# A change to a kernel

A Trainium2 kernel in Tile. Each change is traced through the code before it is run; then its result is given, and at the end why.

## The inputs

From the reference program:

~~~python
D_MODEL = 1024
BATCH = 1
SEQ = 512
DEPTH = 2
GRID_W = 64
CTX_LEN = 256
N_EVEN = (DEPTH + 1) // 2
N_ODD = DEPTH // 2
HEAD_DIM = 64
ATT_HEADS = D_MODEL // (2 * HEAD_DIM)
KV_HEADS = ATT_HEADS // 4
Q_DIM = ATT_HEADS * HEAD_DIM
KV_DIM = KV_HEADS * HEAD_DIM
ATT_COLS = Q_DIM + 2 * KV_DIM
WINDOW = 128
BLOCK = 128
SPAN = BLOCK + 2 * WINDOW
AXIS_DIM = HEAD_DIM // 2
ROPE_BASE = 10000.0
RWKV_N = 64
RWKV_HEADS = D_MODEL // (2 * RWKV_N)
RWKV_DIM = RWKV_HEADS * RWKV_N
DECAY_LORA = 64
ICLR_LORA = 64
GATE_LORA = 128
RWKV_COLS = 3 * RWKV_DIM + DECAY_LORA + ICLR_LORA + GATE_LORA
RWKV_SPLITS = [RWKV_DIM, 2 * RWKV_DIM, 3 * RWKV_DIM,
               3 * RWKV_DIM + DECAY_LORA, 3 * RWKV_DIM + DECAY_LORA + ICLR_LORA]
IN_COLS = ATT_COLS + RWKV_COLS
FOURIER_GROUPS = 4
D_FF = 4 * D_MODEL
N_MOD = 6
NORM_EPS = 1e-6
GN_EPS = 64e-5
NEG_INF = -1e30
kernel_name = "hybrid_swa_rwkv7_fnet_dit"
_drawn_inputs = setup_inputs
def setup_inputs(seed: int = 0) -> dict:
    key = jax.random.key(seed)
    ks = iter(jax.random.split(key, 40))
    nrm = lambda shape, s: jax.random.normal(next(ks), shape, jnp.float32) * s
    uni = lambda shape: jax.random.uniform(next(ks), shape, jnp.float32, 0.0, 0.6)
    D = D_MODEL
    return {
        "x": nrm((BATCH, SEQ, D), 1.0),
        "c": nrm((BATCH, D), 1.0),
        "ctx": nrm((BATCH, CTX_LEN, D), 1.0),
        "c_ctx": nrm((D,), 1.0),
        "ada_w": nrm((DEPTH, D, N_MOD * D), 0.5 * D ** -0.5),
        "ada_b": nrm((DEPTH, N_MOD * D), 0.01),
        "norm1_g": 1.0 + nrm((DEPTH, D), 0.02),
        "norm2_g": 1.0 + nrm((DEPTH, D), 0.02),
        "mix_w_in": nrm((N_EVEN, D, IN_COLS), D ** -0.5),
        "mix_w_out": nrm((N_EVEN, Q_DIM + RWKV_DIM, D), (Q_DIM + RWKV_DIM) ** -0.5),
        "attn_sink": nrm((N_EVEN, ATT_HEADS), 0.5),
        "shift_mu_prev": uni((N_EVEN, RWKV_COLS)),
        "shift_mu_next": uni((N_EVEN, RWKV_COLS)),
        "decay_w0": nrm((N_EVEN, 2, RWKV_DIM), 0.5),
        "decay_w2": nrm((N_EVEN, 2, DECAY_LORA, RWKV_DIM), 0.1),
        "iclr_a0": nrm((N_EVEN, 2, RWKV_DIM), 0.5),
        "iclr_a2": nrm((N_EVEN, 2, ICLR_LORA, RWKV_DIM), 0.1),
        "gate_g2": nrm((N_EVEN, GATE_LORA, RWKV_DIM), GATE_LORA ** -0.5),
        "key_kk": 0.85 + nrm((N_EVEN, RWKV_DIM), 0.05),
        "key_ka": 1.0 + nrm((N_EVEN, RWKV_DIM), 0.05),
        "bonus_rk": nrm((N_EVEN, RWKV_HEADS, RWKV_N), 0.1),
        "lnx_g": 1.0 + nrm((N_EVEN, RWKV_DIM), 0.02),
        "lnx_b": nrm((N_EVEN, RWKV_DIM), 0.01),
        "fourier_w_out": nrm((N_ODD, D, D), D ** -0.5),
        "mlp_w1": nrm((DEPTH, D, D_FF), D ** -0.5),
        "mlp_w2": nrm((DEPTH, D_FF, D), D_FF ** -0.5),
        "final_g": 1.0 + nrm((D,), 0.02),
    }
def setup_inputs(seed=0):
    import zlib
    import numpy as np
    out = dict(_drawn_inputs(seed))
    spreads = {}
    factors = {'ctx': 3.378,
     'norm1_g': 8.0,
     'norm2_g': 18.454,
     'attn_sink': 8.0,
     'decay_w2': 4.517,
     'key_kk': 200.0,
     'key_ka': 55.536,
     'lnx_g': 200.0,
     'lnx_b': 200.0,
     'final_g': 21.271,
     'decay_w0': 7.11,
     'iclr_a0': 6.245,
     'fourier_w_out': 4.443}
    for name, (base, spread) in spreads.items():
        noise = np.random.default_rng([zlib.crc32(name.encode()), seed]).standard_normal(out[name].shape)
        drawn = base * np.exp(spread * noise) if base else spread * noise
        out[name] = __import__('jax').numpy.asarray(drawn.astype(out[name].dtype))
    for name, factor in factors.items():
        out[name] = (out[name] * factor).astype(out[name].dtype)
    return out
~~~

## The kernel

This version passes the check below. Parts that the changes do not touch are left out, as marked.

~~~python
import numpy as np
import concourse.bass as bass
import concourse.tile as tile
from concourse import mybir
F32 = mybir.dt.float32
F32R = mybir.dt.float32r
AF = mybir.ActivationFunctionType
ALU = mybir.AluOpType
AX = mybir.AxisListType
PSUM = bass.MemoryType.PSUM
DRAM = bass.MemoryType.DRAM
D, T, C = 1024, 512, 256
# ... lines 13 to 28 left out
NV = _vec_layout()
def V(t, name, i=None, n=1):
    a, b = _VEC[name]
    if i is None:
        return t[:, a:b]
    return t[:, a + i : a + i + n]
# ... lines 35 to 46 left out
def _consts():
# ... lines 48 to 53 left out
    blk = np.kron(np.eye(2), np.ones((64, 64)))
# ... lines 55 to 77 left out
    inv = np.float32(10000.0) ** (-np.arange(0, 32, 2, dtype=np.float32) / np.float32(32))
# ... lines 79 to 82 left out
    for pp in range(128):
# ... lines 84 to 104 left out
def host(inp):
# ... lines 106 to 111 left out
    vec = np.zeros((128, NV), np.float32)
# ... lines 113 to 148 left out
    tiles = [win[:, rw + o : rw + o + 128] for o in order]
# ... lines 150 to 153 left out
    rows = [np.concatenate([wo[64 * j : 64 * j + 64], wo[256 + 64 * j : 320 + 64 * j]]) for j in range(4)]
# ... lines 155 to 170 left out
def body(tc, I, out):
# ... lines 172 to 175 left out
    const = es.enter_context(tc.tile_pool(name="const", bufs=1))
# ... lines 177 to 182 left out
    def pst(tag, shape=(128, 512), name="ps"):
        p = ps.tile(list(shape), F32, tag=tag, bufs=PSB[tag], name=name)
        for _ in range(WARM.get((PH[0], tag), 0)):
            a = p[:]
            pe.matmul(bass.AP(tensor=a.tensor, offset=a.offset, ap=[a.ap[0], [1, 512]]), identr, identr.unsqueeze(1).to_broadcast([128, 4, 128]), start=True, stop=True)
        return p
    vec = const.tile([128, NV], F32, name="vec")
# ... lines 190 to 193 left out
    def K(name):
        a, b = _CST[name]
        return cst[:, a:b]
# ... lines 197 to 227 left out
        dve.tensor_tensor(sT[:, :, w], sg_[:, 8 * w : 8 * w + 8], V(vec, "cc", 8 * w, 8), ALU.mult)
# ... lines 229 to 294 left out
        act.activation(hi, t, AF.Identity, bias=b)
# ... lines 296 to 309 left out
    def ada_bg(upto):
        while ada_state["i"] < upto:
            i = ada_state["i"]
            col = adv[:, i : i + 1]
            for u in range(2):
                if i < NPA:
                    st = cpg("ada")
                    nc.sync.dma_start(st, I["adaB"][i][:, 512 * u : 512 * u + 512])
                else:
                    st = loadh(I["adaB"][i][:, 512 * u : 512 * u + 512])
                su = sB[:, 512 * u : 512 * u + 512]
                if i < NPA:
                    pool.tensor_tensor(st, st, su, ALU.mult)
                    act.activation(st, st, AF.Identity, accum_out=ad2[:, i, u : u + 1])
                else:
                    dve.tensor_tensor_reduce(st, st, su, 1.0, col if u else V(vec, "adb", i), ALU.mult, ALU.add, col)
            ada_state["i"] += 1
            if i == NPA - 1:
                pool.tensor_tensor(adv[:, :NPA], ad2[:, :, 0], ad2[:, :, 1], ALU.add)
                pool.tensor_tensor(adv[:, :NPA], adv[:, :NPA], V(vec, "adb", 0, NPA), ALU.add)
# ... lines 330 to 338 left out
    def sub(t, base, dims):
        a = t[:]
        return bass.AP(tensor=a.tensor, offset=a.offset + base, ap=[a.ap[0]] + dims)
# ... lines 342 to 362 left out
        row = h2("op", name="row")
# ... lines 364 to 415 left out
        act.activation(h, h, AF.Identity, scale=AB0[:, j, 3:4], bias=AB0[:, j, 1:2])
# ... lines 417 to 433 left out
    P = p1.enter_context(tc.tile_pool(name="P", bufs=1, reuse_waits="tile"))
    def z3(name="z3", dt=F32, shape=(128, TC)):
        return P.tile(list(shape), dt, tag="z3", bufs=5, name=name)
    def p4(shape, name="p4", dt=F32):
        return P.tile(list(shape), dt, tag="p4", bufs=2, name=name)
    def cpg(name, shape=(128, 512)):
        return P.tile(list(shape), F32, tag="cp", bufs=5, name=name)
    def inproj(m, ctx=True):
        if m < GRP:
            return gl_[m], gctx(m)
        phase(f'proj{m}')
        w = split_w(load(I["win"][m]))
        pl = pst("mm")
        for k in range(8):
            with after(("lora", m - LT, k) if ("lora", m - LT, k) in NI else None):
                mm3(pl, w, k, hx[k], k == 0, k == 7)
        pc = None
        if ctx:
            pc = pst("ch" if m < 14 else "mm")
            for k in range(8):
                mm3(pc[:, :C], w, k, hc[k], k == 0, k == 7)
        return pl, pc
    def shifted(m, z, pl, pc=None):
        ctx = pc is not None
# ... lines 458 to 464 left out
    def spill(kind, hp, z, w0=0):
# ... lines 466 to 472 left out
    def key(hp, pl, pc):
        phase(f"key{hp}")
        k = shifted(1 + hp, z3("k"), pl, pc)
        spill("k", hp, k)
        kr = z3("kr")
        act.activation(kr, k, AF.Copy, scale=V(vec, "kkk", hp))
        sq = z3("sq")
        act.activation(sq, kr, AF.Square)
        pn = pst("iv")
        for i in range(6):
            pe.matmul(pn[:, 2 * i : 2 * i + 2], sq[:, 128 * i : 128 * i + 128], K("hind"), start=True, stop=True)
        ns = P.tile([128, 12], F32, tag="ns", bufs=2, name="ns")
        dve.tensor_scalar(ns, pn[:, 0:12], 1e-12, None, ALU.add)
        nr = P.tile([128, 12], F32, tag="nr", bufs=2, name="nr")
        pool.tensor_tensor(nr, ns, pw.to_broadcast([128, 12]), ALU.pow)
        for off, n in ((0, C), (C, T)):
            pb = pst(KPB)
            for i in range(n // 128):
                q = (off // 128 + i) * 2
                for hh in range(2):
                    pe.matmul(pb[64 * hh : 64 * hh + 64, 128 * i : 128 * i + 128], nr[:, q + hh : q + hh + 1].to_broadcast([128, 64]), ident, start=True, stop=True)
            dve.tensor_tensor(kr[:, off : off + n], kr[:, off : off + n], pb[:, :n], ALU.mult)
        spill("kk", hp, kr)
# ... lines 496 to 498 left out
    def lowrank(pl, pc):
# ... lines 500 to 541 left out
    def prep(i):
        phase(f"prep{i}")
        o = Ops()
        o.GQ, o.PR, o.wc = [[], []], [[], []], []
        lat = i >= 2
        for d in range(2):
# ... lines 548 to 553 left out
            if d == 0:
                dve.tensor_tensor_scan(out=Lf, data0=K("scan"), data1=thf, initial=0.0, op0=ALU.mult, op1=ALU.add)
            else:
                dve.tensor_tensor_scan(out=Lf[:, ::-1], data0=K("scan"), data1=thf[:, ::-1], initial=0.0, op0=ALU.mult, op1=ALU.add)
            W = th
            act.activation(W, L, AF.Exp, scale=-KAPPA)
            iW = L
            act.activation(iW, L, AF.Exp, scale=KAPPA)
            wc = P.tile([128, 4, 2], F32, tag="wc", bufs=8, name="wc")
# ... lines 563 to 565 left out
            for c in range(2):
                cs = slice(64 * c, 64 * c + 64)
                if lat:
                    p_ = h2(OPT[i], shape=(128, 4, 128), name="pr")
                else:
                    if c == 0:
                        p2 = h2("ed", shape=(128, 2, 4, 64), name="pr")
# ... lines 573 to 582 left out
                o.PR[d].append(p_)
            qa = W
            dve.scalar_tensor_tensor(qa, ta, 1.0, kk, ALU.add, ALU.mult)
            for hp in range(4):
                act.activation(ta[:, hp, :], ta[:, hp, :], AF.Identity, scale=kac[:, 4 + hp : 5 + hp], bias=kac[:, hp : hp + 1])
            pool.tensor_tensor(ta, ta, k, ALU.mult)
            g_, q_ = (0, 64) if d == 0 else (64, 0)
            for c in range(2):
                cs = slice(64 * c, 64 * c + 64)
# ... lines 592 to 595 left out
        o.wcs = P.tile([128, 2, 2, 4], F32, tag="wcs", bufs=4, name="wcs")
        for d in range(2):
            src = o.wc[d].rearrange("p h c -> p c h")
            pool.tensor_copy(o.wcs[:, :, d, :], src if d == 0 else src[:, ::-1, :])
        return o
    def chunkmats(i, o):
        phase(f"EB{i}")
        lat = i >= 2
        wd = 128 if lat else 64
        o.AB = [sB.rearrange("p (c h e t) -> p c h e t", c=2, h=4, e=2) if (i, d) == (3, 1) else P.tile([128, 2, 4, 2, 64], F32, tag="ab", bufs=7, name="ab") for d in range(2)]
        o.ED, o.NAT = [{}, {}], [{}, {}]
        for j in range(2):
            for d in range(2):
                c = j if d == 0 else 1 - j
                if lat:
                    ed = h2("sg", shape=(128, 4, 2, 64), name="ed")
                for hh in range(2):
                    rows = slice(64 * hh, 64 * hh + 64)
                    p = pst("rk", (128, 4, 128))
                    for hp in range(4):
                        pe.matmul(p[:, hp, :wd], o.GQ[d][c][rows, hp, :], o.PR[d][c][rows, hp, :wd], start=True, stop=True)
                    mk = K("mAB")[:, 64 * d : 64 * d + 64].unsqueeze(1).to_broadcast([128, 4, 64])
                    dve.tensor_tensor(o.AB[d][:, c, :, hh, :], p[:, :, 0:64], mk, ALU.mult)
                    if lat:
                        mk = K("mED")[:, 64 * d : 64 * d + 64].unsqueeze(1).to_broadcast([128, 4, 64])
                        dve.tensor_tensor(ed[:, :, hh, :], p[:, :, 64:128], mk, ALU.mult)
                if lat:
                    nc.sync.dma_start(edd[i - 2, d, c], ed)
    edd = dr.tile([4, 2, 2, 128, 4, 2, 64], F32, name="edd")
    def load_ed(i, o):
        for j in range(2):
            for d in range(2):
                c = j if d == 0 else 1 - j
                o.ED[d][c] = h2("ed", shape=(128, 4, 2, 64), name="edl")
                nc.sync.dma_start(o.ED[d][c], edd[i - 2, d, c])
    def naturals(i, o):
        phase(f"nat{i}")
        for j in range(2):
            for d in range(2):
                c = j if d == 0 else 1 - j
                if i == 5 and j == 1:
                    continue
                gq = o.GQ[d][c]
                for hp in range(4):
                    act.activation(gq[:, hp, :], gq[:, hp, :], AF.Copy, scale=o.wc[d][:, hp, c : c + 1])
                nat = gq.rearrange("p h t -> p (h t)")
                p = pst("rk")
                for hp in range(4):
                    pe.transpose(p[:, 128 * hp : 128 * hp + 128], gq[:, hp, :], ident)
                act.copy(nat, p)
                o.NAT[d][c] = nat
    I2 = ()
    Rt = P.tile([128, 1024], F32, name="Rt")
    pool.memset(Rt, 0.0)
    pool.memset(sub(Rt, 0, [[33, 32]]), 1.0)
    def inverse(i, o):
        phase(f"inv{i}")
        ABf = [o.AB[d].rearrange("p c h e t -> p (c h e) t") for d in range(2)]
        if i in I2:
            M, Mb, tt = h2("E", name="Minv"), h2("E", name="Mb"), sB
        else:
            Mp, tt = p4((128, 1024), "Minv"), p4((128, 1024), "Mt")
            M, Mb = Mp[:, 0:512], Mp[:, 512:1024]
        Mt = tt
        Dg = dr.tile([2, 2, 16, 1024], F32, tag="Dg", bufs=2, name="Dg")
        rows = lambda u, d: slice(64 * u + 32 * d, 64 * u + 32 * d + 32)
        for d in (1, 0):
# ... lines 663 to 666 left out
            for u in range(2):
                if d:
                    nc.sync.dma_start(Mt[rows(u, d), :], Df)
                else:
                    nc.sync.dma_start(M[rows(u, d), :], Df[:, 0:512])
            if d == 0:
                nc.sync.dma_start(Mt[rows(1, 0), 0:496], Df[:, 528:1024])
        def part(t, r, o, dims):
            a = t[r, o : o + 1]
            return bass.AP(tensor=a.tensor, offset=a.offset, ap=[a.ap[0]] + dims)
        by_row, by_col = [[32, 16], [1, 16]], [[1, 16], [32, 16]]
        for u in range(2):
            r = rows(u, 1)
            act.copy(part(M, r, 0, by_row), part(Mt, r, 528 * u, by_col))
            act.copy(part(M, r, 16, by_row), part(Mt, r, 512, by_col))
        act.copy(part(M, rows(1, 0), 0, by_row), part(Mt, rows(1, 0), 0, by_row))
# ... lines 683 to 703 stand in the diff
        act.copy(Yh[up], Rl[up, :, 8:16])
        act.copy(Yb[lo_], Rl[lo_, :, 0:16])
        act.copy(Yb[up], Rl[lo_, :, 0:16])
        act.copy(R[lo_, 512:1024].rearrange("p (i t) -> p i t", t=32)[:, :, 16:32], Rl[up, :, 0:16])
        for step in range(2):
# ... lines 709 to 716 stand in the diff
        act.copy(R3[0:64, 0:16, 24:32], oh[64:128])
        RT = tt
        act.copy(RT[0:64].rearrange("p (i t) -> p i t", t=32), R[0:64].rearrange("p (i t) -> p t i", t=32))
        D2 = dr.tile([2, 2, 16, 32, 32], F32, tag="D2", bufs=2, name="D2")
        D3 = dr.tile([2, 16, 32, 32], F32, tag="D3", bufs=2, name="D3")
        nc.sync.dma_start(D2[0].rearrange("b p i t -> (b p) (i t)"), R[0:32, :])
        nc.sync.dma_start(D3[1].rearrange("p i t -> p (i t)"), R[48:64, :])
        nc.sync.dma_start(D2[1].rearrange("b p i t -> (b p) (i t)"), RT[32:64, :])
        nc.sync.dma_start(D3[0].rearrange("p i t -> p (i t)"), RT[0:16, :])
        Xs = Fm = P.tile([128, 16, 32], F32, tag="Xs", bufs=1, name="Xs")
# ... lines 727 to 734 left out
            pe.matmul(p[96:128, s, :], ABf[0][64:96, s, 32:64], Xs[64:96, s, :], start=True, stop=True)
            pe.matmul(p[0:32, s, :], ABf[1][32:64, s, 0:32], Xs[32:64, s, :], start=True, stop=True)
        act.copy(Fm[96:128], p[96:128])
        dve.tensor_copy(Fm[0:32], p[0:32])
        p = pst("iv", (128, 16, 32))
        for s in range(16):
            pe.matmul(p[64:96, s, :], Fm[96:128, s, :], ABf[0][96:128, s, 32:64], start=True, stop=True)
            pe.matmul(p[32:64, s, :], Fm[0:32, s, :], ABf[1][0:32, s, 0:32], start=True, stop=True)
# ... lines 743 to 751 stand in the diff
        cc = (j, 1 - j)
        last = i == 5 and j == 1
        S = SS["S"]
        Gr = (slice(0, 64), slice(64, 128))
# ... lines 756 to 773 stand in the diff
        pu = pst("ch", (128, 4, 2, 64))
        for hp in range(4):
            for hh in range(2):
                for d in range(2):
                    pe.matmul(pu[Qr[d], hp, hh, :], o.AB[d][Qr[d], cc[d], hp, hh, :], zs[Qr[d], hp, hh, :], start=True, stop=True)
        puf = pu.rearrange("p a b t -> p (a b t)")
        act.activation(vu[0][Qr[0], :], puf[Qr[0], :], AF.Copy, scale=-1.0)
# ... lines 781 to 816 stand in the diff
                    y[w] = h2("op", shape=(128, 4, 128), name="y")
                ysl = y[w][:, :, 64 * cc[d] : 64 * cc[d] + 64]
                if i >= 4:
                    dve.tensor_tensor(ysl, ysl, py[:, d], ALU.add)
                else:
                    act.copy(ysl, py[:, d])
        SS["S"] = Sn
    vtd = dr.tile([6, 128, 512], F32, name="vtd")
    def vproj(hp, pl, pc):
        phase(f"vproj{hp}")
        v = shifted(5 + hp, z3("v"), pl, pc)
        spill("v", hp, v)
        vt = z3("vt", shape=(128, 6, 128))
        for u0, n in ((0, 4), (4, 2)):
            p = pst(VPS[u0 // 4], (128, 4, 128))
            for u in range(n):
                pe.transpose(p[:, u, :], v[:, 128 * (u0 + u) : 128 * (u0 + u) + 128], ident)
            act.copy(vt[:, u0 : u0 + n, :], p[:, :n, :])
        nc.sync.dma_start(vtd[:, :, 128 * hp : 128 * hp + 128].rearrange("w t c -> t w c"), vt)
    def rproj(hp, pl):
        phase("rproj")
        spill("r", hp, shifted(9 + hp, z3("r", shape=(128, T)), pl), 2)
# ... lines 839 to 841 left out
    def rope(zq, writes):
        p = pst("mm")
        pe.matmul(p, K("perm"), zq, start=True, stop=True)
# ... lines 845 to 850 left out
    def rope_tables():
        csn.extend((stp(name="cos"), stp(name="sin")))
        nc.sync.dma_start(csn[0], I["cst"][:, _CST["cos"][0] : _CST["cos"][1]])
        nc.sync.dma_start(csn[1], I["cst"][:, _CST["sin"][0] : _CST["sin"][1]])
    kvd = dr.tile([2, 128, TC], F32, name="kvd")
    def attk(pl, pc):
        phase("attk")
        kz, kc, kl = h2("sg", name="kz"), h2("sg", shape=(128, C), name="kc"), h2("sg", name="kl")
        act.copy(kz, pl)
        act.copy(kc, pc[:, :C])
        rope(kz, [(kl, slice(0, T))])
        nc.sync.dma_start(kvd[0, :, 0:C], kc)
        nc.sync.dma_start(kvd[0, :, C:TC], kl)
    def attv(pl, pc):
        phase("attv")
        vc, vl = h2("sg", shape=(128, C), name="vc"), h2("sg", name="vl")
        act.copy(vc, pc[:, :C])
        act.copy(vl, pl)
        nc.sync.dma_start(kvd[1, :, 0:C], vc)
        nc.sync.dma_start(kvd[1, :, C:TC], vl)
    def attkv():
        phase("attkv")
        kc, kl = h2("sg", shape=(128, C), name="kc"), h2("sg", name="kl")
        vc, vl = h2("sg", shape=(128, C), name="vc"), h2("sg", name="vl")
        for n, (c, l) in enumerate(((kc, kl), (vc, vl))):
            nc.sync.dma_start(c, kvd[n, :, 0:C])
            nc.sync.dma_start(l, kvd[n, :, C:TC])
        for kv in range(2):
            a, b = (0, 64) if kv == 0 else (64, 0)
            kst, k2 = z3("kst", F32R), z3("k2", F32R)
            for kf, o, n in ((kc, 0, C), (kl, C, T)):
                sl = slice(o, o + n)
                act.copy(kst[a : a + 64, sl], kf[a : a + 64, :])
                dve.tensor_tensor(kst[b : b + 64, sl], kf[a : a + 64, :], kst[a : a + 64, sl], ALU.subtract)
                act.copy(k2[a : a + 64, sl], kf[a : a + 64, :])
            pool.memset(k2[b : b + 64, :].bitcast(F32), 0.0)
            pool.memset(k2[b : b + 1, :].bitcast(F32), 1.0)
            pool.memset(k2[b + 32 : b + 33, :].bitcast(F32), 1.0)
            Kst.append(kst)
            K2.append(k2)
        vn = z3("Vn", shape=(128, 6, 128))
        for g in range(2):
            p = pst("mm", (128, 4, 128))
            n = 4 if g == 0 else 2
            for u in range(n):
                q = 4 * g + u
                vz = vc[:, 128 * q : 128 * q + 128] if q < 2 else vl[:, 128 * q - C : 128 * q - C + 128]
                pe.transpose(p[:, u, :], vz, ident)
            act.copy(vn[:, 4 * g : 4 * g + n, :], p[:, :n, :])
        Vn.append(vn)
    qd = dr.tile([4, 128, 4, 128], F32, name="qd")
    def qproj(j, pl):
        phase("attq")
        qz = z3("qz", shape=(128, T))
        act.copy(qz, pl)
        qr = z3("qr", shape=(128, T))
        rope(qz, [(qr, slice(0, T))])
        nc.sync.dma_start(qd[:, :, j, :].rearrange("b p q -> p b q"), qr.rearrange("p (b q) -> p b q", b=4))
    zgd = dr.tile([4, 128, 128], F32, name="zgd")
    def gproj(pl):
        phase("gate")
        zg = shifted(13, z3("zg", shape=(128, T)), pl)
        act.activation(zg, zg, AF.Tanh, scale=0.5)
        dve.tensor_scalar(zg, zg, 0.5, 0.5, ALU.mult, ALU.add)
        nc.sync.dma_start(zgd.rearrange("w p t -> p w t"), zg.rearrange("p (w t) -> p w t", t=128))
    mS = mSr.bitcast(F32)
    att = []
    at = {}
    def span(b):
        return max(b - 1, 0), min(b + 1, 3)
    def attn1(b):
        phase("attn1")
# ... lines 923 to 930 left out
        for kv in range(2):
            a, o = (0, 64) if kv == 0 else (64, 0)
# ... lines 933 to 935 left out
            dve.tensor_tensor(q2[a : a + 64, :], qb[a : a + 64, :], qs[a : a + 64, :], ALU.subtract)
# ... lines 937 to 939 left out
        mx = P.tile([128, 8, 2], F32, tag="mx", bufs=2, name="mx")
        for kv in range(2):
            a = 64 * kv
            for j in range(4):
                h = 4 * kv + j
                js = slice(128 * j, 128 * j + 128)
                sl, sc = pst("mm"), pst("mm")
                ks = slice(C + 128 * t0, C + 128 * t0 + nk)
                pe.matmul(sl[:, :nk], Qst[kv][:, js], Kst[kv][:, ks], start=True, stop=False)
                pe.matmul(sl[:, :nk], Q2[kv][:, js], K2[kv][:, ks], start=False, stop=True)
                pe.matmul(sc[:, :C], Qst[kv][:, js], Kst[kv][:, 0:C], start=True, stop=False)
                pe.matmul(sc[:, :C], Q2[kv][:, js], K2[kv][:, 0:C], start=False, stop=True)
# ... lines 952 to 954 left out
        m1 = P.tile([128, 8], F32, tag="m1", bufs=2, name="m1")
        dve.tensor_reduce(m1, mx, AX.X, ALU.max)
        nm = P.tile([128, 8], F32, tag="nm", bufs=2, name="nm")
        dve.tensor_tensor(nm, m1, sink8, ALU.max)
        esk = P.tile([128, 8], F32, tag="esk", bufs=2, name="esk")
        dve.tensor_tensor(esk, sink8, nm, ALU.subtract)
        act.activation(esk, esk, AF.Exp, scale=0.125)
        dve.tensor_scalar(nm, nm, -1.0, None, ALU.mult)
        pt = pst("mm")
        pe.transpose(pt[0:8, 0:128], nm, ident)
        mh = P.tile([8, 128], F32R, tag="mh", bufs=1, name="mh")
        ml = P.tile([8, 128], F32R, tag="ml", bufs=1, name="ml")
        act.copy(mh, pt[0:8, 0:128])
        dve.tensor_tensor(ml, pt[0:8, 0:128], mh, ALU.subtract)
        for kv in range(2):
            o = 64 if kv == 0 else 0
            for part, mt in ((0, mh), (32, ml)):
                pool.dma_start(Q2[kv][o + part : o + part + 1, :].rearrange("p (j q) -> p j q", j=4), mt[4 * kv : 4 * kv + 4, :])
        at[b] = (Qst, Q2, esk)
    def attn2(b):
        phase("attn2")
        Qst, Q2, esk = at.pop(b)
        t0, t1 = span(b)
        po = pst("mm")
# ... lines 979 to 981 left out
        for i, (kt, eg) in enumerate(zip(keyt, edge)):
            pts = []
            for kv in range(2):
                p = pst("mm")
                pe.matmul(p, Kst[kv][:, kt : kt + 128], Qst[kv], start=True, stop=False)
                pe.matmul(p, K2[kv][:, kt : kt + 128], Q2[kv], start=False, stop=not eg)
                if eg:
                    ng = mSr[:, 256 * (2 - eg) : 256 * (2 - eg) + 128].unsqueeze(1).to_broadcast([128, 4, 128])
                    pe.matmul(p, identr, ng, start=False, stop=True)
                pT = stp(name="pT")
                act.activation(pT, p, AF.Exp, scale=0.125)
                pts.append(pT)
                if accs[kv] is None:
                    accs[kv] = pT
            for kv in range(2):
                pe.matmul(po[64 * kv : 64 * kv + 64, :], Vn[0][:, kt // 128, 64 * kv : 64 * kv + 64], pts[kv], start=(i == 0), stop=(i == len(keyt) - 1))
                if i:
                    pool.tensor_tensor(accs[kv], accs[kv], pts[kv], ALU.add)
        pd = pst("mm")
        for kv in range(2):
            for j in range(4):
                h = 4 * kv + j
                pe.matmul(pd[:, h : h + 1], accs[kv][:, 128 * j : 128 * j + 128], ones1, start=True, stop=True)
        den = P.tile([128, 8], F32, tag="den", bufs=2, name="den")
        dve.tensor_tensor(den, pd[:, 0:8], esk, ALU.add)
        dve.reciprocal(den, den)
        pb = pst("mm")
        for j in range(4):
            for kv in range(2):
                h = 4 * kv + j
                pe.matmul(pb[64 * kv : 64 * kv + 64, 128 * j : 128 * j + 128], den[:, h : h + 1].to_broadcast([128, 64]), ident, start=True, stop=True)
        rb = stp(name="rb")
        act.copy(rb, pb)
        for j in range(4):
# ... lines 1016 to 1028 stand in the diff
        hi, lo = hq("mhi"), hq("mlo")
        act.copy(hi, src)
        dve.tensor_tensor(lo, src, hi, ALU.subtract)
        return hi, lo
    def outhalf(m, half, ins):
        w = split_w([loadh(I["wout"][m][:, 512 * half : 512 * half + 512])])
        p = pst("mm")
        for k in range(4):
# ... lines 1037 to 1040 left out
    def outA(ms):
        phase("outprojA")
        if not ah:
            ah.extend(halves(att[j]) for j in range(4))
        for m in ms:
            xo = h2("sg", name="xo")
            nc.sync.dma_start(xo, I["xT"][m])
            p = outhalf(m, 0, ah)
            dve.scalar_tensor_tensor(xo, p, adv[:, m : m + 1], xo, ALU.mult, ALU.add)
            x1_.append(xo)
    rws = []
    g2 = []
    def read(w):
        phase("read")
# ... lines 1055 to 1060 left out
        bon = cpg("bon", (128, 4, 128))
        nc.sync.dma_start(bon, bond[w - 2])
        pcn = pst("rk", (128, 4, 128))
        pe.matmul(pcn.rearrange("p h t -> p (h t)"), K("cent"), y[w].rearrange("p h t -> p (h t)"), start=True, stop=True)
        yc = y[w]
        act.copy(yc, pcn)
        y2 = cpg("y2", (128, 4, 128))
        act.activation(y2, pcn, AF.Square)
        pvv = pst("ch")
        for hp in range(4):
            pe.matmul(pvv[:, 2 * hp : 2 * hp + 2], y2[:, hp, :], K("hind"), start=True, stop=True)
        vs = P.tile([128, 8], F32, tag="vs", bufs=2, name="vs")
        dve.tensor_scalar(vs, pvv[:, 0:8], 1.0 / 64, 64e-5, ALU.mult, ALU.add)
        vr = P.tile([128, 8], F32, tag="vr", bufs=2, name="vr")
        pool.tensor_tensor(vr, vs, pw.to_broadcast([128, 8]), ALU.pow)
        pbv = pst("rk", (128, 4, 128))
        for hp in range(4):
            for hh in range(2):
                pe.matmul(pbv[64 * hh : 64 * hh + 64, hp, :], vr[:, 2 * hp + hh : 2 * hp + hh + 1].to_broadcast([128, 64]), ident, start=True, stop=True)
        p = pst("ch", (128, 4, 128))
# ... lines 1081 to 1175 stand in the diff
    def later_A(i, sc, g):
        dve.scalar_tensor_tensor(AM[:, i, :], adv[:, sc : sc + 8], 1.0, V(vec, g), ALU.add, ALU.mult)
    US = []
    SQ = {}
    SQP = []
    def squares(x, k):
        sq = SQP[0].tile([128, 512], F32, tag="sqa" if k == 0 else "sq", bufs=1 if k == 0 else 2, name="sq") if SQP else h2("E", name="sq")
        act.activation(sq, x, AF.Square)
# ... lines 1184 to 1189 left out
    def scaled(x, ai, k):
        a = AM[:, ai, k : k + 1]
        hi, lo = hq("uhi"), hq("ulo")
        act.activation(hi, x, AF.Copy, scale=a)
        dve.scalar_tensor_tensor(lo, x, a, hi, ALU.mult, ALU.subtract)
# ... lines 1195 to 1197 left out
    x1 = []
    for m in range(8):
        p = outhalf(m, 1, rws)
        dve.scalar_tensor_tensor(x1_[m], p, adv[:, m : m + 1], x1_[m], ALU.mult, ALU.add)
        x1.append(x1_[m])
        scaled(x1[m], 0, m)
    p1.close()
# ... lines 1205 to 1210 stand in the diff
        return Q.tile(list(shape), dt, tag="zq", bufs=34, name=name)
    def tq(name, shape=(128, 512)):
        return h2("E", shape=shape, name=name)
    NG = 3
    PF = 3
    AXE = 1
    IA = (None, "p1", "p2")
    IB = 2
    def mlp(l, xs, ai, sh, gt, nxt):
# ... lines 1220 to 1222 left out
        rb = norm_rows(Q, SQ, T, "rk")
        gs = []
        for f in range(NG):
            st = load(I["w1"][l, f])
            pr = [tq("wb") for u in range(2)]
            for u in range(2):
                b = adv[:, sh + 4 * u : sh + 4 * u + 4].unsqueeze(2).to_broadcast([128, 4, 128])
                pool.tensor_tensor(pr[u].rearrange("p (k c) -> p k c", k=4), st[u].rearrange("p (k c) -> p k c", k=4), b, ALU.mult)
            w = split_w(st)
            p = pst("ch" if f < 2 else "iv")
# ... lines 1233 to 1235 left out
            pool.tensor_tensor(pr[0], pr[0], pr[1], ALU.add)
            for n in (256, 128):
                pool.tensor_tensor(pr[0][:, 0:n], pr[0][:, 0:n], pr[0][:, n : 2 * n], ALU.add)
            pb = pst("rk")
            pe.matmul(pb[:, 0:1], pr[0][:, 0:128], ones1, start=True, stop=True)
            wb = Q.tile([128, 1], F32, tag="wbs", bufs=NG, name="wbs")
# ... lines 1242 to 1244 left out
        for k in range(8):
            hi, lo = hq("hhi"), hq("hlo")
            mod_split(Q, xs[k], rb, AM[:, ai, k : k + 1], adv[:, sh + k : sh + k + 1], hi, lo, T)
            hs.append((hi, lo))
        phase(f'mlp{l}')
        for half in range(2):
            zs = []
            for f in range(16):
                if l == 0:
                    ada_bg(24 + max(0, 32 * half + f - 3) * 56 // 60)
                r = tq("r")
                if half == 0 and f < NG:
                    dve.tensor_tensor(r, gs[f][0], rb, ALU.mult)
                    act.activation(r, r, AF.Relu, bias=gs[f][1])
                else:
                    w = split_w(load(I["w1"][l, 16 * half + f]))
                    p = pst("mm")
# ... lines 1262 to 1268 left out
                dve.tensor_tensor(lo, s, hi, ALU.subtract)
                zs.append((hi, lo))
            nx = []
            for m in range(8):
                if l == 1 and half == 1 and m == 6:
                    ws = [wk for kh in range(2) for wk in split_w(load(I["w2"][l, half, 7, kh]), True)]
                if l == 1 and half == 1 and m == 7:
                    return last(ws, zs, xs[m], adv[:, gt + m : gt + m + 1])
                p = pst("mm")
                for kh in range(2):
                    if l == 0:
                        ada_bg(24 + (32 * half + 13 + 2 * m + kh) * 56 // 60)
                    w = split_w(load(I["w2"][l, half, m, kh]))
                    for k in range(8):
                        mm3(p, w, k, zs[8 * kh + k], kh == 0 and k == 0, kh == 1 and k == 7)
# ... lines 1284 to 1291 left out
    def pre_fourier(x, m):
        if m == 0:
            later_A(1, 40, "n1g1")
            cst_st = Q.tile([128, 512], F32, name="cs")
# ... lines 1296 to 1298 left out
            dve.tensor_tensor(cslo, cst_st, cshi, ALU.subtract)
            fou["cs"] = cshi, cslo
            fou["B"] = []
            for gp in range(2):
                p = pst("ch", (128, 2, 256))
                for gi in range(2):
                    for k in range(2):
                        c = 32 + 4 * gp + 2 * gi + k
                        pe.matmul(p[:, gi, :], adv[:, c : c + 1].to_broadcast([128, 128]), cst_st[:, 256 * k : 256 * k + 256], start=k == 0, stop=k == 1)
# ... lines 1308 to 1311 left out
        if 1 <= m <= 4:
# ... lines 1313 to 1315 left out
            dve.tensor_tensor(lo, st, hi, ALU.subtract)
# ... lines 1317 to 1320 left out
    def fw_load(m):
# ... lines 1322 to 1324 left out
        dve.scalar_tensor_tensor(wb, st[0], K("onez"), st[1], ALU.mult, ALU.subtract)
        return wa, wb
    def fw_split(m):
        r = []
        for st in fou["w", m]:
            hi, lo = zq("fwhi"), zq("fwlo")
            act.copy(hi, st)
            dve.tensor_tensor(lo, st, hi, ALU.subtract)
# ... lines 1333 to 1337 left out
    rs = norm_rows(Q, SQ, T, "rk", bcast=False)
# ... lines 1339 to 1341 left out
    AB = {}
    for gp in range(2):
        for t in range(4):
            p = pst(("mm", "mm", "mm", "ch", "ch", "iv", "mm", "mm")[4 * gp + t], (128, 2, 256))
            with after("p1" if 4 * gp + t >= IB else None):
                for gi in range(2):
                    g = 2 * gp + gi
                    for k in range(2):
                        hi, lo = hs[2 * g + k]
                        sl = slice(128 * t, 128 * t + 128)
                        ch, cl = cshi[:, 256 * k : 256 * k + 256], cslo[:, 256 * k : 256 * k + 256]
# ... lines 1353 to 1369 left out
    for g in range(4):
        pp = pst("mm"), pst("mm")
# ... lines 1372 to 1410 left out
    for m in range(8):
# ... lines 1412 to 1415 left out
        pq, pp = pst("mm"), pst("mm")
# ... lines 1417 to 1440 left out
        act.activation(y, x, AF.Copy, scale=V(vec, "fg", m))
        ys.append(y)
    def last(ws, zs, x, gt):
        phase('final')
        acc = SQ.pop("a")
        for t0, n in PARTS:
# ... lines 1447 to 1463 left out
            pr = pst("rk")
# ... lines 1465 to 1492 left out
    I = {k: nc.dram_tensor(k + "_in", a.shape, F32, kind="ExternalInput").ap() for k, a in arrays.items()}
# ... lines 1494 to 1499 left out
~~~

## The check

Each version is built for the chip and then run in the instruction-level simulator with its race detector on. The run must end, and the outputs must be finite and agree with the reference within bounds. A version can fail by a data race, a semaphore race, a deadlock, NaN or inf, wrong values, a read of memory that it has not written, or a refusal by the build. The simulator fills memory that was never written with NaN and refuses most reads of bytes that still belong to an earlier tile. Tile gives a tile its slot at its first write; tiles of one tag take their slots in the order in which the code first writes them, while other ready work may be reordered; a deadlock over slots is found when the kernel is built.

## Change 1, to the kernel above

~~~diff
--- before.py
+++ after.py
@@ -683,21 +683,30 @@
         R = Rt
         dve.tensor_scalar(sub(R, 1, [[66, 8]]), sub(M, 1, [[66, 8]]), -1.0, None, ALU.mult)
         pp = P.tile([128, 128], F32, tag="pp", bufs=1, name="pp")
-        for m in (2, 4, 8):
+        for step in range(2):
+            for k in range(2):
+                a = sub(M, 2 + k, [[132, 4], [32, 2], [0, 2]]) if step == 0 else sub(R, k, [[132, 4], [32, 2], [0, 2]])
+                b = sub(R, 66 + 32 * k, [[132, 4], [0, 2], [1, 2]]) if step == 0 else sub(pp, 2 * k, [[4, 4], [0, 2], [1, 2]])
+                dve.tensor_tensor(sub(tt, 16 * k, [[4, 4], [2, 2], [1, 2]]), a, b, ALU.mult)
+            if step == 0:
+                dve.scalar_tensor_tensor(pp[:, 0:16], tt[:, 0:16], -1.0, tt[:, 16:32], ALU.mult, ALU.subtract)
+            else:
+                dve.tensor_tensor(sub(R, 2, [[132, 4], [32, 2], [1, 2]]), sub(tt, 0, [[4, 4], [2, 2], [1, 2]]), sub(tt, 16, [[4, 4], [2, 2], [1, 2]]), ALU.add)
+        for m in (4, 8):
             n, s = 8 // m, 66 * m
             for step in range(2):
                 if step == 0:
-                    a, b, sb_, rb_ = (M, m), (R, 33 * m), s, 32
+                    a, b, sb_, rb_, cb_ = (M, m), (R, 33 * m), s, 32, 1
                 else:
-                    a, b, sb_, rb_ = (R, 0), (pp, 0), m * m, m
+                    a, b, sb_, rb_, cb_ = (R, 0), (pp, 0), m * m, 1, m
                 for w in range(n):
                     dve.tensor_tensor(sub(tt, m * m * m * w, [[m * m, m], [m, m], [1, m]]), sub(a[0], a[1] + s * w, [[32, m], [0, m], [1, m]]),
-                                      sub(b[0], b[1] + sb_ * w, [[0, m], [1, m], [rb_, m]]), ALU.mult)
-                out_ = sub(pp, 0, [[m * m, n], [m, m], [1, m]]) if step == 0 else sub(R, m, [[s, n], [32, m], [1, m]])
+                                      sub(b[0], b[1] + sb_ * w, [[0, m], [cb_, m], [rb_, m]]), ALU.mult)
+                out_ = sub(pp, 0, [[m * m, n], [1, m], [m, m]]) if step == 0 else sub(R, m, [[s, n], [32, m], [1, m]])
                 dve.tensor_reduce(out_, sub(tt, 0, [[m * m * m, n], [m * m, m], [m, m], [1, m]]), AX.X, ALU.add, negate=step == 0)
         lo_, up = slice(0, 64), slice(64, 128)
         Rl = R[:, 0:512].rearrange("p (i t) -> p i t", t=32)
-        Yh = Mb[:, 256:384].rearrange("p (i t) -> p i t", t=8)
+        Yh = Mb[:, 256:384].rearrange("p (t i) -> p i t", t=8)
         Yb = Mb[:, 0:256].rearrange("p (i t) -> p i t", t=16)
         oh = Mb[:, 384:512].rearrange("p (i t) -> p i t", t=8)
         act.copy(Yh[lo_], Rl[up, :, 0:8])
@@ -709,8 +718,8 @@
             ma, a0, a1 = (M, 16, 32) if step == 0 else (Mb, 0, 16)
             for r0 in (0, 8):
                 dve.tensor_tensor(sub(tt, 0, [[128, 8], [16, 8], [1, 16]]), sub(ma, a0 + a1 * r0, [[a1, 8], [0, 8], [1, 16]]),
-                                  sub(Mb, 256, [[0, 8], [1, 8], [8, 16]]) if step == 0 else sub(pp, 0, [[0, 8], [1, 8], [8, 16]]), ALU.mult)
-                dve.tensor_reduce(sub(pp, 8 * r0, [[8, 8], [1, 8]]) if step == 0 else sub(Mb, 384 + 8 * r0, [[8, 8], [1, 8]]),
+                                  sub(Mb, 256, [[0, 8], [16, 8], [1, 16]]) if step == 0 else sub(pp, 0, [[0, 8], [16, 8], [1, 16]]), ALU.mult)
+                dve.tensor_reduce(sub(pp, r0, [[1, 8], [16, 8]]) if step == 0 else sub(Mb, 384 + 8 * r0, [[8, 8], [1, 8]]),
                                   sub(tt, 0, [[128, 8], [16, 8], [1, 16]]), AX.X, ALU.add, negate=step == 0)
         R3 = R.rearrange("p (i t) -> p i t", t=32)
         dve.tensor_copy(R3[0:64, 0:16, 16:24], oh[0:64])
@@ -743,9 +752,7 @@
         act.activation(ABf[0][64:96, :, 32:64], p[64:96], AF.Copy, scale=-1.0)
         dve.tensor_scalar(ABf[1][32:64, :, 0:32], p[32:64], -1.0, None, ALU.mult)
     SS = {"S": None, "i": 0}
-    Sbd = [P.tile([128, 2, 4, 128], F32, name=f"Sbd{i}") for i in range(2)]
-    for t in Sbd:
-        pool.memset(t, 0.0)
+    St = [P.tile([128, 2, 4, 64], F32, name=f"St{i}") for i in range(2)]
     y = {}
     def chain_step(i, j, o):
         phase(f"chain{i}")
@@ -756,18 +763,18 @@
         Qr = (slice(64, 128), slice(0, 64))
         vu = [cpg("vu") for d in range(2)]
         for d in range(2):
-            pool.memset(vu[d][Qr[d], :], 0.0)
             nc.sync.dma_start(vu[d][Gr[d], :], vtd[HW[i][d], 64 * cc[d] : 64 * cc[d] + 64, :])
         hcol = lambda hp, hh: slice(128 * hp + 64 * hh, 128 * hp + 64 * hh + 64)
         pz = pst("ch", (128, 4, 2, 64))
         for hp in range(4):
             for hh in range(2):
                 for d in range(2):
-                    pe.matmul(pz[Qr[d], hp, hh, :], o.AB[d][:, cc[d], hp, hh, :], vu[d][:, hcol(hp, hh)], start=hp + hh == 0, stop=S is None and hp + hh == 4)
+                    pe.matmul(pz[Qr[d], hp, hh, :], o.AB[d][Gr[d], cc[d], hp, hh, :], vu[d][Gr[d], hcol(hp, hh)], start=hp + hh == 0, stop=S is None and hp + hh == 4)
         if S is not None:
             for hp in range(4):
-                for d in range(2):
-                    pe.matmul(pz[Qr[d], hp], o.PR[d][cc[d]][:, hp, 0:64], S[:, d, hp], start=False, stop=hp == 3)
+                for hh in range(2):
+                    for d in range(2):
+                        pe.matmul(pz[Qr[d], hp, hh, :], o.PR[d][cc[d]][Gr[hh], hp, 0:64], S[Gr[hh], d, hp, :], start=False, stop=hp + hh == 4)
         zs = cpg("zs", (128, 4, 2, 64))
         act.copy(zs[:, 0:2], pz[:, 0:2])
         dve.tensor_copy(zs[:, 2:4], pz[:, 2:4])
@@ -781,36 +788,30 @@
         dve.tensor_scalar(vu[1][Qr[1], :], puf[Qr[1], :], -1.0, None, ALU.mult)
         Sn = None
         if not last:
-            Sn = Sbd[SS["i"] % 2]
+            Sn = St[SS["i"] % 2]
             SS["i"] += 1
             psn = pst("ch", (128, 2, 4, 64))
             for hp in range(4):
                 for d in range(2):
                     for hh in range(2):
-                        rows = slice(64 * hh, 64 * hh + 64)
-                        pe.matmul(psn[rows, d, hp, :], o.NAT[d][cc[d]][:, hcol(hp, hh)], vu[d][:, hcol(hp, hh)], start=True, stop=True)
+                        pe.matmul(psn[Gr[hh], d, hp, :], o.NAT[d][cc[d]][:, hcol(hp, hh)], vu[d][:, hcol(hp, hh)], start=True, stop=True)
             f8 = lambda t: t.rearrange("p d h t -> p (d h) t")
-            if S is not None:
+            if S is None:
+                act.copy(f8(Sn), f8(psn))
+            else:
                 tm = P.tile([128, 8, 64], F32, tag="tm", bufs=1, name="tm")
-                for hh in range(2):
-                    rows = slice(64 * hh, 64 * hh + 64)
-                    pool.tensor_tensor(tm[rows], f8(S)[rows, :, rows], o.wcs[rows, j].rearrange("p d h -> p (d h)").unsqueeze(2).to_broadcast([64, 8, 64]), ALU.mult)
-            for hh in range(2):
-                rows = slice(64 * hh, 64 * hh + 64)
-                if S is None:
-                    act.copy(f8(Sn)[rows, :, rows], f8(psn)[rows])
-                else:
-                    dve.tensor_tensor(f8(Sn)[rows, :, rows], f8(psn)[rows], tm[rows], ALU.add)
+                pool.tensor_tensor(tm, f8(S), o.wcs[:, j].rearrange("p d h -> p (d h)").unsqueeze(2).to_broadcast([128, 8, 64]), ALU.mult)
+                dve.tensor_tensor(f8(Sn), f8(psn), tm, ALU.add)
         if i >= 2:
             py = pst("ch", (128, 2, 4, 64))
             for hp in range(4):
                 for d in range(2):
                     for hh in range(2):
-                        rows = slice(64 * hh, 64 * hh + 64)
-                        pe.matmul(py[rows, d, hp, :], S[:, d, hp, rows], o.PR[d][cc[d]][:, hp, 64:128], start=True, stop=False)
+                        pe.matmul(py[Gr[hh], d, hp, :], vu[d][:, hcol(hp, hh)], o.ED[d][cc[d]][:, hp, hh, :], start=hp + d == 0, stop=False)
+            for hp in range(4):
+                for d in range(2):
                     for hh in range(2):
-                        rows = slice(64 * hh, 64 * hh + 64)
-                        pe.matmul(py[rows, d, hp, :], vu[d][:, hcol(hp, hh)], o.ED[d][cc[d]][:, hp, hh, :], start=False, stop=True)
+                        pe.matmul(py[Gr[hh], d, hp, :], S[Gr[hh], d, hp, :], o.PR[d][cc[d]][Gr[hh], hp, 64:128], start=False, stop=hp + d == 4)
             for d in range(2):
                 w = HW[i][d]
                 if w not in y:
@@ -1016,13 +1017,16 @@
             js = slice(128 * j, 128 * j + 128)
             dve.tensor_tensor(att[j][:, 128 * b : 128 * b + 128], po[:, js], rb[:, js], ALU.mult)
     bond = dr.tile([4, 128, 4, 128], F32, name="bond")
+    blkr = P.tile([128, 4, 128], F32, name="blkr")
+    for hp in range(4):
+        act.activation(blkr[:, hp, :], K("blk"), AF.Copy, scale=V(vec, "rk", hp))
     def bonus(w):
         phase("bonus")
         k, v, r = (page(kd, w, stp) for kd in ("k", "v", "r"))
+        dve.tensor_tensor(r, r, k, ALU.mult)
+        p = pst("mm", (128, 4, 128))
         for hp in range(4):
-            dve.scalar_tensor_tensor(r[:, hp, :], r[:, hp, :], V(vec, "rk", hp), k[:, hp, :], ALU.mult, ALU.mult)
-        p = pst("mm", (128, 4, 128))
-        pe.matmul(p.rearrange("p h t -> p (h t)"), K("blk"), r.rearrange("p h t -> p (h t)"), start=True, stop=True)
+            pe.matmul(p[:, hp, :], blkr[:, hp, :], r[:, hp, :], start=True, stop=True)
         dve.tensor_tensor(v, v, p, ALU.mult)
         nc.sync.dma_start(bond[w - 2], v)
     def halves(src):
@@ -1081,95 +1085,64 @@
         for hp in range(4):
             pe.matmul(p[:, hp, :], g2[0][:, 128 * hp : 128 * hp + 128], zg, start=True, stop=True)
         for hp in range(4):
-            dve.scalar_tensor_tensor(yc[:, hp, :], yc[:, hp, :], V(vec, "lng", hp), pbv[:, hp, :], ALU.mult, ALU.mult)
-            dve.scalar_tensor_tensor(yc[:, hp, :], yc[:, hp, :], V(vec, "lnb", hp), bon[:, hp, :], ALU.add, ALU.add)
+            act.activation(bon[:, hp, :], bon[:, hp, :], AF.Identity, bias=V(vec, "lnb", hp))
+        dve.tensor_tensor(yc, yc, pbv, ALU.mult)
+        for hp in range(4):
+            dve.scalar_tensor_tensor(yc[:, hp, :], yc[:, hp, :], V(vec, "lng", hp), bon[:, hp, :], ALU.mult, ALU.add)
         dve.tensor_tensor(yc, yc, p, ALU.mult)
         sl = slice(128 * (w - 2), 128 * (w - 1))
         for hp in range(4):
             act.copy(rws[hp][0][:, sl], yc[:, hp, :])
             dve.tensor_tensor(rws[hp][1][:, sl], yc[:, hp, :], rws[hp][0][:, sl], ALU.subtract)
-    late = []
     LT = 2
-    S0 = 0
     KPB = 'rk'
     VPS = ('ch', 'ch')
     ADM = {m: 2 for m in [5, 6, 7, 8, 9, 10, 11, 12, 16, 17, 18, 19]}
-    def tile_(m, post, ctx=True):
+    O, PR = {}, {}
+    POST = {0: lowrank, 13: lambda pl, pc: gproj(pl), 14: attk, 15: attv}
+    for hp in range(4):
+        POST[1 + hp] = lambda pl, pc, hp=hp: key(hp, pl, pc)
+        POST[5 + hp] = lambda pl, pc, hp=hp: vproj(hp, pl, pc)
+        POST[9 + hp] = lambda pl, pc, hp=hp: rproj(hp, pl)
+        POST[16 + hp] = lambda pl, pc, hp=hp: qproj(hp, pl)
+    def do_tile(m):
         if 0 <= m - LT < 4:
             lora(m - LT)
-        pr = inproj(m, ctx)
+        PR[m] = inproj(m, m < 9 or m in (14, 15))
         with after("sh" if "sh" in NI else None):
             ada_bg(min(ada_state["i"] + ADM.get(m, 0), 24))
-        while late:
-            late.pop(0)()
-        late.append(lambda: post(*pr))
-    O = {}
-    PC, PI, PS, PA = (0, 300, 0, 0, 0, 0), (0, 1000, 1000, 2000, 1000, 500), (2000, 1000, 2000, 500, 1000, 0), (200, 1000, 0, 200, 500, 200)
-    EMO = (0, 0, 1, 0, 0, 0)
-    def pri(n):
-        return tc.high_priority(offset=n) if n else ExitStack()
-    def stage(i):
-        with pri(PS[i]):
-            O[i] = prep(i)
-            chunkmats(i, O[i])
-            naturals(i, O[i])
-    def invert(i):
-        with pri(PI[i]):
-            inverse(i, O[i])
-    tile_(0, lowrank)
-    for hp in range(4):
-        tile_(1 + hp, lambda pl, pc, hp=hp: key(hp, pl, pc))
-    for hp in range(4):
-        tile_(5 + hp, lambda pl, pc, hp=hp: vproj(hp, pl, pc))
-        if hp == S0:
-            late.append(lambda: stage(0))
-            late.append(lambda: invert(0))
-    for hp in range(4):
-        tile_(9 + hp, lambda pl, pc, hp=hp: rproj(hp, pl), ctx=False)
-    def flush():
-        while late:
-            late.pop(0)()
-    def qtile(j):
-        tile_(16 + j, lambda pl, pc: qproj(j, pl), ctx=False)
-    fill = {
-        0: [lambda: attn1(0)],
-        1: [lambda: bonus(2)],
-        2: [lambda: attn2(0), lambda: bonus(3)],
-        3: [lambda: attn1(1), lambda: bonus(4)],
-        4: [lambda: attn2(1), lambda: attn1(3), lambda: bonus(5)],
-        5: [lambda: attn2(3), lambda: attn1(2), lambda: attn2(2), lambda: outA(range(8)), lambda: read(3), lambda: read(4)],
-    }
-    late.append(lambda: stage(1))
-    rope_tables()
-    late.append(lambda: invert(1))
-    tile_(14, attk)
-    tile_(15, attv)
-    late.append(lambda: stage(2))
-    for j in range(4):
-        qtile(j)
-    tile_(13, lambda pl, pc: gproj(pl), ctx=False)
-    flush()
-    invert(2)
-    attkv()
-    for i in range(6):
-        if i >= 2:
+    def do_stage(i):
+        O[i] = prep(i)
+        chunkmats(i, O[i])
+        naturals(i, O[i])
+    def do_chain(i, j):
+        if i >= 2 and j == 0:
             load_ed(i, O[i])
-        for j in range(2):
-            with pri(PC[i]):
-                chain_step(i, j, O[i])
-        if i < 3 and not EMO[i]:
-            stage(i + 3)
-            invert(i + 3)
-        for f in fill[i]:
-            with pri(PA[i]):
-                f()
-        if i < 3 and EMO[i]:
-            stage(i + 3)
-            invert(i + 3)
-        del O[i]
-        ada_bg(14 + 2 * i)
-    for w in (2, 5):
-        read(w)
+        chain_step(i, j, O[i])
+        if j == 1:
+            del O[i]
+            ada_bg(14 + 2 * i)
+    WORK = {"tile": do_tile, "post": lambda m: POST[m](*PR.pop(m)), "stage": do_stage, "inv": lambda i: inverse(i, O[i]),
+            "rope": rope_tables, "kv": attkv, "chain": do_chain, "logits": attn1, "attn": attn2, "bonus": bonus,
+            "out": lambda: outA(range(8)), "read": read}
+    PLAN = """
+    tile 0, tile 1, post 0, tile 2, post 1, tile 3, post 2, tile 4, post 3, tile 5, post 4, tile 6, post 5, stage 0:2000, inv 0,
+    tile 7, post 6, tile 8, post 7, tile 9, post 8, tile 10, post 9, tile 11, post 10, tile 12, post 11, rope, tile 14, post 12, stage 1:1000,
+    inv 1:300, tile 15, post 14, tile 16, post 15, stage 2:2000, tile 17, post 16, tile 18, post 17, tile 19, post 18, tile 13, post 19,
+    post 13, inv 2:1000, kv,
+    chain 0 0, chain 0 1, stage 3:500, inv 3:2000, logits 0:200,
+    chain 1 0:300, chain 1 1:300, bonus 2:1000, stage 4:1000, inv 4:1000,
+    chain 2 0, chain 2 1, attn 0, bonus 3, stage 5, inv 5:500,
+    chain 3 0, chain 3 1, logits 1:200, bonus 4:200,
+    chain 4 0, chain 4 1, attn 1:500, logits 3:500, bonus 5:500,
+    chain 5 0, chain 5 1, attn 3:200, logits 2:200, attn 2:200, out:200, read 3:200, read 4:200,
+    read 2, read 5
+    """
+    for piece in PLAN.replace("\n", " ").split(","):
+        what, _, ahead = piece.strip().partition(":")
+        what, *args = what.split()
+        with tc.high_priority(offset=int(ahead)) if ahead else ExitStack():
+            WORK[what](*map(int, args))
     ada_bg(24)
     phase("outproj")
     silu_row(sB, 0, [h2("op", name="sr") for u in range(2)])
@@ -1205,6 +1178,7 @@
     p2 = ExitStack()
     Q = p2.enter_context(tc.tile_pool(name="Q", bufs=1, reuse_waits="tile"))
     SQP.append(Q)
+    Q.tile([128, 8], F32, name="zpad")
     def xt(name):
         return h2("sg", name=name)
     def zq(name, dt=F32R, shape=(128, 512)):
~~~

### Trace

1. Hunks in order.
- `inverse`: size 2 peeled into strided DVE ops on `M`, `R`, `tt`, `pp`; `pp` and `Yh` stored transposed.
- `Sbd` [128,2,4,128], memset, becomes `St` [128,2,4,64], no memset.
- `vu` memset removed; first `pz` matmuls contract over `Gr[d]` only; state matmuls into `pz` split by `hh`, operands on rows `Gr[hh]`.
- `Sn` update on all partitions; `py` matmuls reordered, new start flags, state operands on `Gr[hh]`.
- `blkr` added; `bonus` uses four matmuls; `read` moves the `lnb` bias to ScalarE.
- Schedule rewritten as `PLAN`; `zpad` declared in `Q`.

2. Peeled size 2. The old loop, m=2, step 0, formed pp[4w+2i+j] = −Σk M[2+132w+32i+k]·R[66+132w+j+32k]. New: `a` = M[2+k+132w+32i], `b` = R[66+32k+132w+j], written to tt[16k+4w+2i+j]; pp = (−tt0) − tt1. Equal. Step 1: R[k+132w+32i]·pp[2k+4w+j], summed into R[2+132w+32i+j]. Equal to the old step 1. For w=3 the highest `R` read is 66+32+396+1 = 495, below 512. The reads of `tt` cover 0:32, both halves written by the k loop.

3. Sizes 4 and 8. Step 0 writes element (i,j) at pp[m²w+i+mj]. Step 1 reads with `cb_`=m, `rb_`=1: (j,k) at mj+k, which is element (k,j). The product is unchanged; for m=8, n=1, the highest index is 63.

4. `Yh` as "p (t i)": element (i,t) sits at 256+16t+i. The read `[[0,8],[16,8],[1,16]]` takes (c,k) at 256+16c+k, which is Yh[k,c]. The `pp` write puts (r,c) at r0+r+16c; r0=8, r=7, c=7 gives 127, the last element. Step 1 reads 16c+k, element (k,c). Writer and reader agree.

5. Is `vu[d][Qr[d]]` read unwritten without the memset? The `pz` matmuls now read only `vu[d][Gr[d], ...]`, which the DMA fills. The full-height reads in `psn` and `py` come after `act.activation(vu[0][Qr[0], :], ...)` and `dve.tensor_scalar(vu[1][Qr[1], :], ...)`. Those two lines close it. The dropped rows used to multiply zeros, so the sum is the same.

6. Is `St` read unwritten? In `chain 0 0`, S is None and `act.copy(f8(Sn), f8(psn))` fills St0 on 128 partitions; `psn` is written for both `hh`. `chain 0 1` reads St0 and writes St1 whole; `chain 1 0` reads St1, writes St0. At the last step `Sn` is None and St is only read. Row block hh of the compact state is the old diagonal block, so every value matches.

7. Start flags of `py`. [128,2,4,64] fp32 is 2048 bytes per partition, one bank. `start=hp + d == 0` is true for hh=0 (partitions 0:64) and hh=1 (64:128), separate quadrants. Later matmuls of the first loop overwrite cleared columns, the second loop accumulates. The Trainium skill, PSUM — Partial Sum Buffer, gives this as a working idiom for disjoint columns, and says the stop flag has no effect. `hp + d == 4` lands on the last pair.

8. Row tiles of the first `pz` loop. `pz` is one bank: 4·2·64·4 = 2048 bytes. d=0: operands start at partition 0, output on 64:128. d=1: operands start at 64, output on 0:64. The two row tiles alternate in one bank but write different quadrants, and each quadrant sees one row tile in this loop. This stays a possible refusal at bank granularity, not a same-quadrant collision.

9. Row tiles of the state loop into `pz`, first run in `chain 0 1`. hp=0:
- hh=0, d=0: operands rows 0:64, output partitions 64:128, columns 0:64.
- hh=0, d=1: rows 0:64, output 0:64, columns 0:64.
- hh=1, d=0: rows 64:128, output 64:128, columns 64:128.
- hh=1, d=1: rows 64:128, output 0:64, columns 64:128.
hp=1 returns to rows 0:64 at columns 128:192; hp=3 ends on rows 64:128, columns 448:512. Partitions 64:128 of this bank are thus written from row tile 0 and, two instructions later, from row tile 64; likewise 0:64. All are 64-row by 64-column tiles, one tiling mode. The loop boundary has the same shape: the first loop's last d=1 matmul (rows 64:128, output 0:64) is followed two instructions on by rows 0:64 into output 0:64.

10. Does anything order these writes? The old loop used `o.PR[d][cc[d]][:, hp, 0:64]` with `S[:, d, hp]`, all 128 rows, so no row tiles met there. The new matmuls write disjoint columns and share only read operands, so no data dependency separates hh=0 from hh=1; Tile gives two TensorE instructions queue order only. The Trainium skill, TensorE: Matmul & The Clock Gate, states that matmuls start and end in program order, but that matmuls in different row groups run concurrently, a few nanoseconds apart. The Trainium skill, PSUM — Partial Sum Buffer, states that writes from different row tiles of one tiling mode into one bank and quadrant collide, at four or more columns with an error; these have 64. `chunkmats` avoids this by taking a fresh `pst("rk", ...)` inside its `hh` loop. No printed line does so here. This is a PSUM bank conflict, independent of the schedule.

11. State loop into `py`: rows `Gr[hh]` into output `Gr[hh]`, so each quadrant sees one row tile within that loop. It first runs at i=2, after step 9's point.

12. `blkr[p,hp,q]` = blk[p,q]·rk[p,hp]; the contraction over p with r·k gives the old sum. It is written outside any function, before `PLAN` runs; PSUM outputs have disjoint columns and nothing accumulates. In `read`, (yc·pbv)·lng + (bon+lnb) differs from the old form by rounding only; `bon` is in SBUF, and each DVE op has one PSUM input at most.

13. Schedule. The old order ran each `post` one tile late, `stage(0)`/`invert(0)` after post 5, `stage(1)` after post 12, `stage(2)` after post 15. `PLAN` repeats this, with offsets equal to PS, PI and PA. One difference: with `EMO = (0, 0, 1, ...)` the printed old order had `stage 4` before `bonus 2`; `PLAN` puts `bonus 2` first. `bonus` takes its pages through `stp`, whose pool lines are left out, so slot pressure cannot be traced. `load_ed` now falls under offsets PC[2..5], all zero.

14. Space: `St` frees 2·2048 bytes, `blkr` adds 2048; `P` shrinks. `zpad` is never written, so it never takes a slot.

15. Weighing. Index rewrites, removed memsets and start flags close. The certain fault is step 10: different row tiles writing one bank and quadrant of `pz` back to back, first met in `chain 0 1`. A build refusal of that same pattern, or a slot deadlock from the moved `bonus 2`, is possible but not shown by the printed lines. The forecast is a PSUM bank conflict reported as a data race.

Verdict before the run: it fails with a data race (chance of passing: 17 in 100).

### Result

The version failed with a data race.

~~~text
PsumBankConflict: PSUM bank conflict (core 0): PE WRITE(ps_3264) and the earlier PE WRITE(ps_3264) both use PSUM bank 2, partitions 0-31, and nothing orders them: the earlier instruction is PE instruction #1519 and engine PE is only synchronized with PE instructions through #1503. PSUM collision: two Tensor Engine matmuls from different row tiles (stationary operands at SBUF partitions 64 and 0, tiling mode 64x64) write the same PSUM bank quadrant (partitions 0-63 and 0-63) without ordering. The PE array runs different row tiles of one tiling mode concurrently; on trn2 this is NRT error 1004 (PSUM_COLLISION) at 4 or more fp32 columns per matmul and silently wrong sums at 1-2 columns.
Prior Instruction I-3280 :  PE Matmult out=[dt.float32@ps_3264_set+448:[[512, 64], [1, 64]]] in=[dt.float32@vu_3261_set+33216:[[512, 64], [1, 64]], dt.float32@ab_1413_set+65984:[[1024, 64], [1, 64]]] start_tensor_calc=False stop_tensor_calc=False tile_size=(64, 64) tile_position=(64, 0) 
Current Instruction I-3282 :  PE Matmult out=[dt.float32@ps_3264_set:[[512, 64], [1, 64]]] in=[dt.float32@St0_636_set+256:[[512, 64], [1, 64]], dt.float32@pr_1392_set:[[512, 64], [1, 64]]] start_tensor_calc=False stop_tensor_calc=False tile_size=(64, 64) tile_position=(0, 0) 
~~~

## Trying a fix

Steps 9 and 10 found this fault. The earlier write, #1519 (`I-3280`, tile position (64, 0), offset 448), is the first loop at hp=3, hh=1, d=1. The current write, `I-3282` at (0, 0) with `St0`+256, is the state loop at hp=0, hh=0, d=1. `pz` can keep only the terms with hh equal to d.

~~~diff
--- before.py
+++ after.py
@@ -772,11 +772,15 @@
                     pe.matmul(pz[Qr[d], hp, hh, :], o.AB[d][Gr[d], cc[d], hp, hh, :], vu[d][Gr[d], hcol(hp, hh)], start=hp + hh == 0, stop=S is None and hp + hh == 4)
         if S is not None:
+            px = pst("ch", (128, 4, 2, 64))
             for hp in range(4):
                 for hh in range(2):
                     for d in range(2):
-                        pe.matmul(pz[Qr[d], hp, hh, :], o.PR[d][cc[d]][Gr[hh], hp, 0:64], S[Gr[hh], d, hp, :], start=False, stop=hp + hh == 4)
+                        pe.matmul((pz if hh == d else px)[Qr[d], hp, hh, :], o.PR[d][cc[d]][Gr[hh], hp, 0:64], S[Gr[hh], d, hp, :], start=hh != d, stop=hh != d or hp == 3)
         zs = cpg("zs", (128, 4, 2, 64))
         act.copy(zs[:, 0:2], pz[:, 0:2])
         dve.tensor_copy(zs[:, 2:4], pz[:, 2:4])
+        if S is not None:
+            for d in range(2):
+                dve.tensor_tensor(zs[Qr[d], :, 1 - d, :], zs[Qr[d], :, 1 - d, :], px[Qr[d], :, 1 - d, :], ALU.add)
         pu = pst("ch", (128, 4, 2, 64))
         for hp in range(4):
~~~

Each quadrant of `pz` now sees only row tile `Gr[d]`, and each quadrant of `px` only `Gr[1 - d]`. The added term differs by rounding alone. `px` needs a second live `ch` bank; `mlp` likely holds two already, so a slot deadlock is unlikely. The larger risk is `py`, where full-height matmuls are followed by 64-row ones at rows 64:128 in the same bank; those are different tiling modes, which the message does not accuse. Chance of passing: 77 in 100.

The patched version passed the check.

The pass confirms the cause: moving the terms with hh unlike d into `px` leaves one row tile per quadrant of `pz`, which cures the fault. The check accepted the `py` order too, but the patched version was not run on a chip. The compact `St` and dropped memsets stay; given up are one more `ch` bank and two DVE adds per step with a state. That `mlp` holds two `ch` banks was guessed; the lines that set `PSB`, and so the number of `ch` banks, are left out.

## Why change 1 failed

The message and the Trainium skill, PSUM — Partial Sum Buffer, agree on the rule: different row tiles of one tiling mode must not write one bank and quadrant unordered. Disjoint columns do not help: Tile gives these two TensorE instructions queue order only. The original kernel used 128-row operands in both loops, so no row tiles met in `pz`. With 64 columns a chip would raise error 1004.

The trace in hindsight. Step 9 decided it: its last sentence, on the loop boundary, is the reported pair. Steps 10 and 15 stressed the hh=0/hh=1 pair, which comes later in issue order and was not reported; the patched version removes it too, by sending the terms with hh unlike d to `px`.

Step 13 is false in "offsets equal to PS, PI and PA": `PI[1]` is 1000, `PLAN` has `inv 1:300`. "One difference" is false as well, for that reason.

Step 13 rested on left-out `stp` lines. The build neither refused the pattern (steps 8, 15) nor found a slot deadlock from the moved `bonus 2`.

To carry over. When full-height matmul operands are narrowed to row slices, list for each PSUM bank and quadrant the start partition of the operands of every matmul that writes it, across loop boundaries too. Two different row tiles of one tiling mode must not write one bank and quadrant with neither a wait nor an explicit drain between them; separate PSUM tiles are one cure, and different quadrants of one bank are no conflict.
